# First-norm residual rows 0 to 3 scaled into side buffers and spilled in two transfers, with recounted spill waits

A Trainium2 kernel in raw Bass, reviewed for correctness before it was run.

## The reference

~~~python
import jax, jax.numpy as jnp
from jax import lax
import numpy as np
D_MODEL = 1024
BATCH = 1
SEQ = 1024
DEPTH = 1
GRID_W = 64
HEAD_DIM = 64
RW_HEADS = 4
RW_WIDTH = RW_HEADS * HEAD_DIM
RW_DECAY_RANK = 32
RW_ICLR_RANK = 32
RW_GATE_RANK = 64
RW_GN_EPS = 64e-5
NA_HEADS = 4
NA_WIDTH = NA_HEADS * HEAD_DIM
NA_WIN_ROWS = 8
NA_WIN_COLS = 16
MLA_HEADS = 8
MLA_Q_RANK = 256
MLA_KV_RANK = 128
MLA_NOPE_DIM = 64
MLA_ROPE_DIM = 32
MLA_V_DIM = 64
MLA_WIDTH = MLA_HEADS * MLA_V_DIM
ROPE_THETA = 10000.0
Q_BLOCK = 128
MIX_WIDTH = RW_WIDTH + NA_WIDTH + MLA_WIDTH
RW_IN = 3 * RW_WIDTH + 2 * RW_DECAY_RANK + 2 * RW_ICLR_RANK + RW_GATE_RANK
NA_IN = 3 * NA_WIDTH
MLA_IN = MLA_Q_RANK + MLA_KV_RANK + MLA_ROPE_DIM
IN_WIDTH = RW_IN + NA_IN + MLA_IN
D_FF = -(-8 * D_MODEL // (3 * 256)) * 256
DN_ALPHA = (2 * DEPTH) ** 0.25
DN_BETA = (8 * DEPTH) ** -0.25
LN_EPS = 1e-5
RMS_EPS = 1e-6
NEG_INF = -1e30
kernel_name = "hybrid_rwkv7_natten2d_mla_encoder"
def layer_norm(x, g, b):
    xf = x.astype(jnp.float32)
    mu = xf.mean(-1, keepdims=True)
    var = jnp.square(xf - mu).mean(-1, keepdims=True)
    return ((xf - mu) * lax.rsqrt(var + LN_EPS) * g + b).astype(x.dtype)
def rms_norm(x, g):
    xf = x.astype(jnp.float32)
    return (xf * lax.rsqrt(jnp.square(xf).mean(-1, keepdims=True) + RMS_EPS) * g).astype(x.dtype)
def rope_tables(T):
    inv_freq = jnp.power(ROPE_THETA, -jnp.arange(0, MLA_ROPE_DIM, 2, dtype=jnp.float32) / MLA_ROPE_DIM)
    ang = jnp.arange(T, dtype=jnp.float32)[:, None] * inv_freq[None, :]
    return jnp.cos(ang), jnp.sin(ang)
def apply_rope(x, cos, sin):
    x1, x2 = jnp.split(x, 2, axis=-1)
    return jnp.concatenate([x1 * cos - x2 * sin, x2 * cos + x1 * sin], -1).astype(x.dtype)
def centred_token_shift(p, mu):
    zero = jnp.zeros_like(p[:, :1])
    prev = jnp.concatenate([zero, p[:, :-1]], 1)
    nxt = jnp.concatenate([p[:, 1:], zero], 1)
    return p + mu[0] * (prev - p) + mu[1] * (nxt - p)
def wkv7_scan(r, decay, k, v, a, b, inclusive):
    B, T, H, N = r.shape
    xs = tuple(jnp.moveaxis(t.astype(jnp.float32), 1, 0) for t in (r, decay, k, v, a, b))
    def step(S, inp):
        r_t, w_t, k_t, v_t, a_t, b_t = inp
        sa = jnp.einsum('bhvk,bhk->bhv', S, a_t)
        S_new = S * w_t[:, :, None, :] + sa[..., None] * b_t[:, :, None, :] + v_t[..., None] * k_t[:, :, None, :]
        y = jnp.einsum('bhvk,bhk->bhv', S_new if inclusive else S, r_t)
        return S_new, y
    S0 = jnp.zeros((B, H, N, N), jnp.float32)
    _, ys = lax.scan(step, S0, xs)
    return jnp.moveaxis(ys, 0, 1)
def rwkv7_mixer(p, mu, w0, w2, a0, a2, g2, k_k, k_a, r_k, gn_g, gn_b):
    B, T, _ = p.shape
    f32 = jnp.float32
    p = centred_token_shift(p, mu)
    W, Rd, Ra = RW_WIDTH, RW_DECAY_RANK, RW_ICLR_RANK
    r, k, v, wd, ad, gd = jnp.split(p, [W, 2 * W, 3 * W, 3 * W + 2 * Rd, 3 * W + 2 * Rd + 2 * Ra], -1)
    wd = wd.reshape(B, T, 2, Rd)
    ad = ad.reshape(B, T, 2, Ra)
    log_w = -jax.nn.softplus(-(w0 + jnp.einsum('btdr,drc->btdc', jnp.tanh(wd), w2))) - 0.5
    decay = jnp.exp(-jnp.exp(log_w.astype(f32)))
    iclr = jax.nn.sigmoid(a0 + jnp.einsum('btdr,drc->btdc', ad, a2))
    gate = jax.nn.sigmoid(gd) @ g2
    def heads(t):
        return t.reshape(*t.shape[:-1], RW_HEADS, HEAD_DIM)
    kk = heads(k * k_k).astype(f32)
    kk = kk / jnp.maximum(jnp.sqrt(jnp.sum(kk * kk, -1, keepdims=True)), 1e-12)
    k_dir = heads(k[:, :, None, :] * (1.0 + (iclr - 1.0) * k_a))
    a_h = heads(iclr).astype(f32)
    dec_h = heads(decay)
    rh, vh = heads(r), heads(v)
    y_fwd = wkv7_scan(rh, dec_h[:, :, 0], k_dir[:, :, 0], vh, -kk, kk * a_h[:, :, 0], True)
    def flip(t):
        return jnp.flip(t, 1)
    y_bwd = flip(wkv7_scan(flip(rh), flip(dec_h[:, :, 1]), flip(k_dir[:, :, 1]), flip(vh),
                           flip(-kk), flip(kk * a_h[:, :, 1]), False))
    y = y_fwd + y_bwd
    mu_y = y.mean(-1, keepdims=True)
    var_y = jnp.square(y - mu_y).mean(-1, keepdims=True)
    yn = ((y - mu_y) * lax.rsqrt(var_y + RW_GN_EPS)).reshape(B, T, W) * gn_g + gn_b
    bonus = jnp.sum(rh.astype(f32) * k_dir[:, :, 0].astype(f32) * r_k, -1, keepdims=True) * vh.astype(f32)
    out = (yn + bonus.reshape(B, T, W)) * gate
    return out.astype(p.dtype)
def neighbourhood_attention(p, rpb):
    B, T, _ = p.shape
    rows = T // GRID_W
    kr = min(NA_WIN_ROWS, rows)
    kc = NA_WIN_COLS
    q, k, v = jnp.split(p, 3, -1)
    grid = lambda t: t.reshape(B, rows, GRID_W, NA_HEADS, HEAD_DIM)
    q, k, v = grid(q), grid(k), grid(v)
    i = jnp.arange(rows)
    row_start = jnp.clip(i - kr // 2, 0, rows - kr)
    key_rows = row_start[:, None] + jnp.arange(kr)[None, :]
    j = jnp.arange(GRID_W)
    col_start = jnp.clip(j - kc // 2, 0, GRID_W - kc)
    col_mask = (j[None, :] >= col_start[:, None]) & (j[None, :] < col_start[:, None] + kc)
    kg = jnp.take(k, key_rows, axis=1)
    vg = jnp.take(v, key_rows, axis=1)
    s = jnp.einsum('biqhd,birkhd->bhiqrk', q, kg).astype(jnp.float32) * (HEAD_DIM ** -0.5)
    dr = key_rows - i[:, None] + (NA_WIN_ROWS - 1)
    dc = jnp.clip(j[None, :] - j[:, None] + (kc - 1), 0, 2 * kc - 2)
    bias = rpb[:, dr[:, None, :, None], dc[None, :, None, :]]
    s = jnp.where(col_mask[:, None, :], s + bias[None].astype(jnp.float32), NEG_INF)
    prob = jax.nn.softmax(s, axis=(-2, -1))
    o = jnp.einsum('bhiqrk,birkhd->biqhd', prob.astype(v.dtype), vg)
    return o.reshape(B, T, NA_WIDTH)
def mla_attention(p, q_norm_g, w_q_b, kv_norm_g, w_kv_b, cos, sin):
    B, T, _ = p.shape
    c_q, c_kv, k_pe = jnp.split(p, [MLA_Q_RANK, MLA_Q_RANK + MLA_KV_RANK], -1)
    q = (rms_norm(c_q, q_norm_g) @ w_q_b).reshape(B, T, MLA_HEADS, MLA_NOPE_DIM + MLA_ROPE_DIM)
    kv = (rms_norm(c_kv, kv_norm_g) @ w_kv_b).reshape(B, T, MLA_HEADS, MLA_NOPE_DIM + MLA_V_DIM)
    q_nope, q_pe = jnp.split(q, [MLA_NOPE_DIM], -1)
    k_nope, v = jnp.split(kv, [MLA_NOPE_DIM], -1)
    q_pe = apply_rope(q_pe, cos[:, None, :], sin[:, None, :])
    k_pe = apply_rope(k_pe, cos, sin)
    q = jnp.concatenate([q_nope, q_pe], -1)
    k = jnp.concatenate([k_nope, jnp.broadcast_to(k_pe[:, :, None, :], (B, T, MLA_HEADS, MLA_ROPE_DIM))], -1)
    scale = (MLA_NOPE_DIM + MLA_ROPE_DIM) ** -0.5
    nb = T // Q_BLOCK
    qb = jnp.moveaxis(q.reshape(B, nb, Q_BLOCK, MLA_HEADS, -1), 1, 0)
    def attend(q_blk):
        s = jnp.einsum('bqhd,bkhd->bhqk', q_blk, k).astype(jnp.float32) * scale
        prob = jax.nn.softmax(s, axis=-1)
        return jnp.einsum('bhqk,bkhd->bqhd', prob.astype(v.dtype), v)
    o = lax.map(attend, qb)
    return jnp.moveaxis(o, 0, 1).reshape(B, T, MLA_WIDTH)
def setup_inputs(seed: int = 0) -> dict:
    key = jax.random.key(seed)
    ks = list(jax.random.split(key, 40))
    f32 = jnp.float32
    L = DEPTH
    def nrm(idx, shape, scale):
        return jax.random.normal(ks[idx], shape, f32) * scale
    return {
        "x": nrm(0, (BATCH, SEQ, D_MODEL), 1.0),
        "ln_in_g": 1.0 + nrm(1, (D_MODEL,), 0.05),
        "ln_in_b": nrm(2, (D_MODEL,), 0.02),
        "w_in": nrm(3, (L, D_MODEL, IN_WIDTH), D_MODEL ** -0.5),
        "rw_mu": jax.random.uniform(ks[4], (L, 2, RW_IN), f32, 0.0, 0.5),
        "rw_w0": jax.random.uniform(ks[5], (L, 2, RW_WIDTH), f32, -6.0, -1.0),
        "rw_w2": nrm(6, (L, 2, RW_DECAY_RANK, RW_WIDTH), 0.1),
        "rw_a0": nrm(7, (L, 2, RW_WIDTH), 0.1),
        "rw_a2": nrm(8, (L, 2, RW_ICLR_RANK, RW_WIDTH), 0.1),
        "rw_g2": nrm(9, (L, RW_GATE_RANK, RW_WIDTH), RW_GATE_RANK ** -0.5),
        "rw_k_k": 0.85 + nrm(10, (L, RW_WIDTH), 0.05),
        "rw_k_a": 1.0 + nrm(11, (L, RW_WIDTH), 0.05),
        "rw_r_k": nrm(12, (L, RW_HEADS, HEAD_DIM), 0.1),
        "rw_gn_g": 1.0 + nrm(13, (L, RW_WIDTH), 0.05),
        "rw_gn_b": nrm(14, (L, RW_WIDTH), 0.02),
        "na_rpb": nrm(15, (L, NA_HEADS, 2 * NA_WIN_ROWS - 1, 2 * NA_WIN_COLS - 1), 0.1),
        "mla_q_norm_g": 1.0 + nrm(16, (L, MLA_Q_RANK), 0.05),
        "mla_w_q_b": nrm(17, (L, MLA_Q_RANK, MLA_HEADS * (MLA_NOPE_DIM + MLA_ROPE_DIM)), MLA_Q_RANK ** -0.5),
        "mla_kv_norm_g": 1.0 + nrm(18, (L, MLA_KV_RANK), 0.05),
        "mla_w_kv_b": nrm(19, (L, MLA_KV_RANK, MLA_HEADS * (MLA_NOPE_DIM + MLA_V_DIM)), MLA_KV_RANK ** -0.5),
        "w_out": nrm(20, (L, MIX_WIDTH, D_MODEL), DN_BETA * MIX_WIDTH ** -0.5),
        "ln1_g": 1.0 + nrm(21, (L, D_MODEL), 0.05),
        "ln1_b": nrm(22, (L, D_MODEL), 0.02),
        "w_ffn_gate": nrm(23, (L, D_MODEL, D_FF), D_MODEL ** -0.5),
        "w_ffn_up": nrm(24, (L, D_MODEL, D_FF), D_MODEL ** -0.5),
        "w_ffn_down": nrm(25, (L, D_FF, D_MODEL), DN_BETA * D_FF ** -0.5),
        "ln2_g": 1.0 + nrm(26, (L, D_MODEL), 0.05),
        "ln2_b": nrm(27, (L, D_MODEL), 0.02),
    }
def reference(x, ln_in_g, ln_in_b, w_in, rw_mu, rw_w0, rw_w2, rw_a0, rw_a2, rw_g2, rw_k_k, rw_k_a,
              rw_r_k, rw_gn_g, rw_gn_b, na_rpb, mla_q_norm_g, mla_w_q_b, mla_kv_norm_g, mla_w_kv_b,
              w_out, ln1_g, ln1_b, w_ffn_gate, w_ffn_up, w_ffn_down, ln2_g, ln2_b):
    B, T, _ = x.shape
    cos, sin = rope_tables(T)
    h = layer_norm(x, ln_in_g, ln_in_b)
    for l in range(DEPTH):
        p = h @ w_in[l]
        p_rw, p_na, p_mla = jnp.split(p, [RW_IN, RW_IN + NA_IN], -1)
        o_rw = rwkv7_mixer(p_rw, rw_mu[l], rw_w0[l], rw_w2[l], rw_a0[l], rw_a2[l], rw_g2[l],
                           rw_k_k[l], rw_k_a[l], rw_r_k[l], rw_gn_g[l], rw_gn_b[l])
        o_na = neighbourhood_attention(p_na, na_rpb[l])
        o_mla = mla_attention(p_mla, mla_q_norm_g[l], mla_w_q_b[l], mla_kv_norm_g[l], mla_w_kv_b[l], cos, sin)
        mix = jnp.concatenate([o_rw.astype(h.dtype), o_na.astype(h.dtype), o_mla.astype(h.dtype)], -1) @ w_out[l]
        h = layer_norm(DN_ALPHA * h + mix, ln1_g[l], ln1_b[l])
        ff = (jax.nn.silu(h @ w_ffn_gate[l]) * (h @ w_ffn_up[l])) @ w_ffn_down[l]
        h = layer_norm(DN_ALPHA * h + ff, ln2_g[l], ln2_b[l])
    return h
_drawn_inputs = setup_inputs
def setup_inputs(seed=0):
    import zlib
    import numpy as np
    out = dict(_drawn_inputs(seed))
    spreads = {}
    factors = {'rw_w2': 8.0,
     'rw_a0': 8.0,
     'rw_k_k': 45.276,
     'rw_k_a': 7.073,
     'rw_r_k': 3.642,
     'rw_gn_g': 21.827,
     'rw_gn_b': 64.0,
     'na_rpb': 43.491,
     'mla_q_norm_g': 8.0,
     'mla_kv_norm_g': 8.0,
     'ln1_b': 2.715,
     'ln2_b': 3.12}
    for name, (base, spread) in spreads.items():
        noise = np.random.default_rng([zlib.crc32(name.encode()), seed]).standard_normal(out[name].shape)
        drawn = base * np.exp(spread * noise) if base else spread * noise
        out[name] = __import__('jax').numpy.asarray(drawn.astype(out[name].dtype))
    for name, factor in factors.items():
        out[name] = (out[name] * factor).astype(out[name].dtype)
    return out
~~~

## The kernel before

This version passed the check below.

Parts that the change does not touch are left out, as marked.

~~~python
from contextlib import ExitStack
import concourse.bass as bass
from concourse import mybir
F32 = mybir.dt.float32
F32R = mybir.dt.float32r
ALU = mybir.AluOpType
ACT = mybir.ActivationFunctionType
AX = mybir.AxisListType
ds = bass.ds
P = 128
T = 1024
D = 1024
NT = T // P
KT = D // P
HALF = 512
NH = T // HALF
D_FF = 2816
FT = D_FF // P
LN_EPS, RMS_EPS, GN_EPS = 1e-5, 1e-6, 64e-5
ALPHA = 2 ** 0.25
DECAY_SCALE = 0.6065306597126334
M_R, M_K, M_V, M_LORA, M_GATE, M_NQ, M_NK, M_CQ, M_CKV = 0, 2, 4, 6, 7, 8, 10, 12, 14
NM = 15
NSHIFT = 8
PW = T + 2
LEVELS = 5
C_ID, C_HEADS, C_ONES, C_REC_F, C_REC_B, C_BEFORE_F, C_BEFORE_B, C_LV = 0, 1, 2, 3, 4, 5, 6, 7
C_LVT = C_LV + LEVELS - 1
C_COLS = C_LVT + LEVELS - 1
C_OWN, C_BLOCK = C_COLS + 1, C_COLS + 2
NC = C_COLS + 3
PARAMS = {}
# ... lines 33 to 40 left out
NPAR = _params()
HF = FT // 2
IN_BANKS = ((0, 2, 1, 3, 4, 5, 6, 7), (1, 3, 4, 5, 6, 7, 4, 5))
NORMED_BY_ACT, NORMED_BY_DVE = (0, 1, 4, 6), (2, 3, 5, 7)
TURNED_BY_DVE = [(1, 1), (1, 4), (1, 7)]
TURNED_BY_ACT = [(hf, k) for hf in range(NH) for k in range(KT) if (hf, k) not in TURNED_BY_DVE]
IN_TURNS = (len(TURNED_BY_ACT), len(TURNED_BY_DVE))
RING = [(phase, f, w) for phase in range(3) for f in range(HF) for w in range(2)]
SPLITS = [p for r in RING for p in ([r, (3, r[1], 0)] if r[0] == 2 and r[2] else [r])]
STEPS = list(dict.fromkeys(p[:2] for p in SPLITS))
LEFT_AT = {p: n + 1 for n, p in enumerate(SPLITS)}
RIGHT_AT = {p: n + 1 for n, p in enumerate(STEPS)}
RING_AT = {p: n for n, p in enumerate(RING)}
NSLOTS = 4
TURN_BANKS = (1, 5, 3, 7)
FF = [(0, 1), (0, 2), (1, 1), (1, 2)] + [(f, p) for p in (3, 5, 6, 7, 4) for f in range(2)]
FF += [(2, p) for p in (2, 5, 1, 6, 3, 7)]
FF += [(f - (p == 4), p) for f in range(3, FT) for p in (1, 4, 5, 2, 6, 3, 7)] + [(FT - 1, 4)]
FF_AT = {p: n + 1 for n, p in enumerate(FF)}
NPARTS = 7
OPERAND_AT = {1: 4, 2: 8, 3: 12, 5: 14, 6: 16, 7: 18, 4: 20}
KEPT = 10
BACK = FT - KEPT
# ... lines 64 to 69 left out
NDR, NDC = 15, 31
HOPS = [(kind, m) for m in range(1, 5) for kind in ("G", "GT", "D", "E")] + [(kind, 0) for kind in ("G5", "D5", "G6", "D6")]
BESIDE = {0: ("R1-",), 1: ("tok0-",), 2: ("U1-",), 3: ("A1+",), 4: ("U0-",), 5: ("Y1-",), 7: ("A0+",), 8: ("Y0-",),
          9: ("S0-",), 10: ("V0",), 11: ("KR1",), 12: ("S1-",), 13: ("V1",), 14: ("tok1",), 15: ("KR0",), 16: ("R0",),
          17: ("AX1",), 18: ("AX0",)}
TOGETHER = ("G6", "D6")
ONCE = {n: (("gate", "rk")[n // 2 % 2], n // 4, n % 2) for n in range(8)}
# ... lines 77 to 90 left out
PLAN = plan()
LEVEL_JOBS = {kind for kind, _ in HOPS}
ACT_JOBS = [j for j in PLAN if j[0] in ("A", "G", "GT", "D", "G5", "D5", "G6", "tok", "V", "AX", "U", "gate")]
DVE_JOBS = [j for j in PLAN if j[0] in ("A", "E", "D5", "D6", "KR", "R", "S", "Y", "rk")]
DONE_AT = {j: n + 1 for n, j in enumerate(PLAN)}
ACT_AT = {j: n + 1 for n, j in enumerate(ACT_JOBS)}
DVE_AT = {j: n + 1 for n, j in enumerate(DVE_JOBS)}
LEV_AT = {(d, m, i): 8 * i + 2 * (m - 1) + d + 1 for i in range(NT) for m in range(1, 5) for d in range(2)}
XT_AT = {(d, m, i): 20 * i + 2 * (m - 1) + d + 1 for i in range(NT) for m in range(1, 5) for d in range(2)}
XTC_AT = {(d, m, i): 10 * i + 2 * (m - 1) + d + 1 for i in range(NT) for m in range(1, 5) for d in range(2)}
TURNED_AT = {(d, i): 10 * i + d + 9 for i in range(NT) for d in range(2)}
FIRST_HALF_AT = {i: 20 * i + 12 for i in range(NT)}
TURNED_OWN_AT = {i: 20 * i + 16 for i in range(NT)}
OTHER_HALF_AT = {i: 20 * i + 20 for i in range(NT)}
# ... lines 105 to 128 left out
BANKS, PREVIOUS = bank_plan()
# ... lines 130 to 143 left out
def hybrid_encoder(nc, a, out):
    with ExitStack() as ctx:
        def sb(name, cols, dt=F32):
            return ctx.enter_context(nc.sbuf_tensor(name, [P, cols], dt))
        def sem(name):
            return ctx.enter_context(nc.semaphore(name))
        resid_dram = nc.dram_tensor("resid_spill", (P, NT * D), F32, kind="Internal").ap()
        act_dram = nc.dram_tensor("act_spill", (P, BACK * T), F32, kind="Internal").ap()
        na_dram = nc.dram_tensor("na_scales", (2, 2 * T), F32, kind="Internal").ap()
        inv_dram = nc.dram_tensor("mla_scales", (2, T), F32, kind="Internal").ap()
# ... lines 154 to 174 left out
        ident = cst(C_ID)
        resid = reg(X0, 8192).rearrange("p (t c) -> p t c", t=NT)
        mix = reg(MIX0, 8192).rearrange("p (m t) -> p m t", m=8)
        proj = reg(PR0, NM * PW).rearrange("p (m t) -> p m t", m=NM)
        v_na = reg(VN0, 2048).rearrange("p (t c) -> p t c", t=NT)
        NSLOT = 2
# ... lines 181 to 197 left out
        NU = 32
        Q_UNIT, K_UNIT, V_UNIT, G_UNITS = 2, 9, 12, list(range(14, 29, 2))
# ... lines 200 to 202 left out
        def window(row):
            first = min(max(row - 4, 0), 8)
            return first, first - row + 7
        rope_sb = reg(HT0, T)
# ... lines 207 to 213 left out
        NE = 4
# ... lines 215 to 221 left out
        SUMMED = 4
        e_sums = [reg(X0 + 6144, T), reg(WK0 + 3200, T)]
        g_max = stats[:, 136:152].rearrange("p (b c) -> p b c", b=2)
        HEADS = 8
        MLA_SCALE = 96 ** -0.5
# ... lines 227 to 242 left out
        V_BANKS = (2, 3, 0, 1)
# ... lines 244 to 250 left out
        PRODS = (3, 6, 8, 10)
# ... lines 252 to 268 left out
        X = [heads4() for d in range(2)]
# ... lines 270 to 299 left out
        NTILES = 48
# ... lines 301 to 306 left out
        W_OUT_AT = (44 * 1024, 45 * 1024, guard_at + 1792, 16 * 1024, 17 * 1024, 18 * 1024, 19 * 1024, 46 * 1024)
        W_OUT_EARLY = (3, 4, 5, 6)
        ROUNDED = W_OUT_EARLY
        FIRST_ROWS = 3
# ... lines 311 to 313 left out
        w_out_lo = {k: [rounded(f"w_out_lo{k}_{n}", W_OUT_AT[k] + HALF * n, HALF) for n in range(2)] for k in ROUNDED}
        mix_rounded = rounded("mix_rounded", MIX0 + 1024 * ROUNDED[0], 1024 * len(ROUNDED)).rearrange(
            "p (k t) -> p k t", k=len(ROUNDED))
        def rows_raw(t):
            return mix[:, ROUNDED[0]:ROUNDED[-1] + 1, t * P:t * P + P]
        def rows_hi(t):
            return mix_rounded[:, :, (t - FIRST_ROWS) * P:(t - FIRST_ROWS) * P + P]
        def rows_lo(t):
            return mix_rounded[:, :, t * P:t * P + P]
        def raw_place(k, n):
            return reg(W_OUT_AT[k] + HALF * n, HALF)
        def place_of(k, hf):
            return 1 - hf if k in (5, 6) else hf
        def w_out_half(k, hf):
            at = W_OUT_AT[k] + HALF * (1 - hf if k in (5, 6) else hf)
            return reg(at, HALF)
        ln1_rows = [part_of(n, 0, 1024) for n in (48, 49)]
        raw_gate, raw_up = ([reg(1024 * (20 + 2 * b + n), 1024) for b in range(2)] for n in range(2))
        part_ring = [[rounded(f"part{n}_{part}", 1024 * (36 + (n + 1) % NPARTS) + HALF * j, HALF) for j, part in enumerate(("hi", "lo"))]
                     for n in range(NPARTS)]
        h_raw = [reg(1024 * at, 4096) for at in (24, 8)]
        b_first, b_second = ([h_raw[hf][:, 2048 * n:2048 * n + 2048] for hf in range(2)] for n in range(2))
        H_PLACES = {1: ((28, 29), (30, 31)), 2: ((32, 33), (34, 35)), 3: ((12, 13), (14, 15)), 5: ((16, 17), (18, 19)),
                    6: ((44, 45), (46, 47)), 7: ((8, 9), (0, 1)), 4: ((10, 11), (24, 25))}
        h_part = {p: [[rounded(f"h{p}_{part}{i}", 1024 * at[i], 1024) for i in range(2)] for part, at in
                      zip(("hi", "lo"), H_PLACES[p])] for p in H_PLACES}
        T_SUMS = {5: b_first[1], 6: b_second[1], 7: b_first[0], 4: b_second[0]}
        summand = reg(1024 * 43, 1024).rearrange("p (b c) -> p b c", b=2)
        def mixed_bank(t):
            return 0 if t == 2 else 4 + 2 * (t % 2)
        ACT_PLACES = (2, 3, 26, 27, 4, 5, 6, 7, 48, 49)
        BACK_PLACES = (32, 33, 34, 35, 44, 45, 46, 47, 12, 13, 14, 15)
        RESID_PLACES = (8, 9, 10, 11, 24, 25, 0, 1)
# ... lines 347 to 355 left out
        NBOTH = 3
# ... lines 357 to 388 left out
        psum = ctx.enter_context(nc.psum_tensor("psum", [P, 8, HALF], F32))
# ... lines 390 to 407 left out
        dve, pool_own = sem("dve_own"), sem("pool_own")
        var_ready, sd_ready, norm_ready = sem("var_ready"), sem("sd_ready"), sem("norm_ready")
        ln_tr, h_tmp_ready, h_hi_ready, h_lo_ready = sem("ln_tr"), [sem("h_tmp_a"), sem("h_tmp_v")], sem("h_hi_ready"), sem("h_lo_ready")
        resid_ready, spilled = sem("resid_ready"), sem("spilled")
        weights_in = [sem(f"weights_in{s}") for s in range(4)]
        p_hi_ready, p_lo_ready, wv_hi_ready, wv_lo_ready = (sem("p_hi_ready"), sem("p_lo_ready"), sem("wv_hi_ready"),
# ... lines 414 to 451 left out
        def computed(eng, job):
            eng.wait_ge(job_done, DONE_AT[job])
        gn_mean, gn_centred, gn_sq, gn_var, gn_ms, gn_sd, o_rw = (
            sem("gn_mean"), sem("gn_centred"), sem("gn_sq"), sem("gn_var"), sem("gn_ms"), sem("gn_sd"), sem("o_rw"))
        w_out_in, resid_in, rows1_in = [sem(f"w_out_in{k}") for k in range(4)], sem("resid_in"), sem("rows1_in")
        mixed, sum1, spilled1 = sem("mixed"), sem("sum1"), sem("spilled1")
        w_out_used, out_hi_ready, out_lo_ready = sem("w_out_used"), sem("out_hi_ready"), sem("out_lo_ready")
        part_hi, part_lo, block_sums, part_copied, part_added = (sem("part_hi"), sem("part_lo"), sem("block_sums"),
                                                                 sem("part_copied"), sem("part_added"))
        t_sums, first_sums, act_out = sem("t_sums"), sem("first_sums"), sem("act_out")
        wd_one_in, wd_both_in = [sem(f"wd_one_in{b}") for b in range(2)], [sem(f"wd_both_in{b}") for b in range(NBOTH)]
        ff_done, silu_ready, ff_ready = sem("ff_done"), sem("silu_ready"), sem("ff_ready")
        left_hi_ready, right_hi_ready, left_lo_ready, right_lo_ready = (
            sem("left_hi_ready"), sem("right_hi_ready"), sem("left_lo_ready"), sem("right_lo_ready"))
# ... lines 466 to 491 left out
        def right_summed(eng, step):
            phase, f = step
            eng.wait_ge(right_sums, {1: max(2, 3 * f + 1), 2: 3 * HF + f + 1, 3: min(3 * f + 5, 3 * HF)}[phase])
        def one_count(phase, f):
            return 16 * ((phase // 2) * ((HF + 1 - f % 2) // 2) + f // 2 + 1)
# ... lines 497 to 499 left out
        def _(sp):
            for t in range(4):
                sp.dma_start(resid[:, t, :], a["x"][t]).then_inc(rows_in_place[t], 16)
            sp.dma_start(ident, a["consts"][:, 0:P]).then_inc(ident_in, 16)
            for s in range(NSLOT):
                sp.dma_start(w_raw[s], a["w_in"][s]).then_inc(weights_in[s], 16)
            for t in range(4, NT):
                sp.dma_start(resid[:, t, :], a["x"][t]).then_inc(late_rows_in[t // 2 - 2], 16)
            sp.dma_start(consts[:, P:], a["consts"][:, P:]).then_inc(const_in, 16)
            sp.dma_start(wv_raw, a["w_nv"]).then_inc(wv_in, 16)
# ... lines 510 to 578 left out
            for k in W_OUT_EARLY:
                sp.dma_start(w_out_half(k, 0), a["w_out"][k, :, 0:HALF]).then_inc(w_out_in[0], 16)
            sp.wait_ge(out_v, len(DVE_JOBS))
            sp.dma_start(reg(W_OUT_AT[7], 1024), a["w_out"][7]).then_inc(w_out_in[1], 16)
            for k in W_OUT_EARLY:
                sp.dma_start(w_out_half(k, 1), a["w_out"][k, :, HALF:1024]).then_inc(w_out_in[2], 16)
            for k in range(2):
                sp.dma_start(reg(W_OUT_AT[k], 1024), a["w_out"][k]).then_inc(w_out_in[3], 16)
            sp.dma_start(reg(X0, 8192), resid_dram).then_inc(resid_in, 16)
            for f in range(2):
                sp.dma_start(raw_gate[f], a["w_gate"][f]).then_inc(weights_in[f], 16)
                sp.dma_start(raw_up[f], a["w_up"][f]).then_inc(weights_in[2 + f], 16)
            sp.wait_ge(gn_ms, 2)
            for b in range(2):
                sp.dma_start(ln1_rows[b], a["rows"][2 + b:3 + b, :].partition_broadcast(P)).then_inc(rows1_in, 16)
            def put_residual(t, n):
                sp.wait_ge(resid_ready, NT + t + n)
                sp.dma_start(resid_dram[:, 1024 * t:1024 * (t + n)], reg(1024 * t, 1024 * n)).then_inc(spilled1, 16)
            put_residual(0, 4)
            def put_out(f):
                sp.wait_ge(ff_ready, count_at(2, f, 1))
                sp.wait_ge(first_sums, f // 2 + 1)
                sp.dma_start(act_dram[:, T * f:T * f + T], part_of(ACT_PLACES[f % KEPT], 0, T)).then_inc(act_out, 16)
            for f in range(2, FT):
                if 5 <= f <= NT:
                    sp.wait_ge(spilled1, 16 * (f - 4))
                    put_residual(f - 1, 1)
                sp.wait_ge(part_lo, FF_AT[f - 2, 7])
                sp.dma_start(raw_gate[f % 2], a["w_gate"][f]).then_inc(weights_in[f % 2], 16)
                sp.wait_ge(part_lo, FF_AT[f - 2, 4])
                sp.dma_start(raw_up[f % 2], a["w_up"][f]).then_inc(weights_in[2 + f % 2], 16)
                if f % 2 == 0 and 0 <= f - 4 < BACK:
                    if f > 4:
                        sp.wait_ge(act_out, 16 * (f - 4))
                    put_out(f - 4)
                    put_out(f - 3)
            def load_one(phase, f):
                d = 0 if phase == 0 else 1024
                sp.dma_start(wd_one[f % 2], a["w_down"][f, :, d:d + 1024]).then_inc(wd_one_in[f % 2], 16)
            def load_both(f):
                sp.dma_start(wd_both[f % NBOTH].rearrange("p d f c -> p (d f c)"), a["w_down"][f]).then_inc(wd_both_in[f % NBOTH], 16)
            def both_used(f):
                sp.wait_ge(right_lo_ready, RIGHT_AT[1, f])
                right_summed(sp, (3, f))
            def bring_back(f):
                sp.dma_start(reg(1024 * BACK_PLACES[f], T), act_dram[:, T * f:T * f + T]).then_inc(rows_in_place[f // 4], 16)
            sp.wait_ge(part_lo, FF_AT[FT - 2, 7])
            load_one(0, 0)
            sp.wait_ge(part_lo, FF_AT[FT - 2, 4])
            load_one(0, 1)
            sp.wait_ge(act_out, 16 * BACK)
            sp.wait_ge(spilled1, 16 * 5)
            sp.wait_ge(ff_done, FF_AT[FT - 1, 2])
            for f in range(4):
                bring_back(f)
            sp.wait_ge(right_lo_ready, RIGHT_AT[0, 0])
            load_one(0, 2)
            sp.wait_ge(ff_done, FF_AT[FT - 1, 6])
            for f in range(4, 8):
                bring_back(f)
            sp.wait_ge(right_lo_ready, RIGHT_AT[0, 1])
            load_one(0, 3)
            sp.wait_ge(ff_done, FF_AT[FT - 1, 3])
            for f in range(8, 10):
                bring_back(f)
            sp.wait_ge(ff_done, FF_AT[FT - 1, 4])
            for f in range(4, HF):
                sp.wait_ge(right_lo_ready, RIGHT_AT[0, f - 2])
# ... lines 647 to 652 left out
                if f >= 5:
                    for t in ((f - 5,) if f < 9 else range(2 * f - 14, 2 * f - 12)):
                        sp.dma_start(resid2[t], resid_dram[:, 1024 * t:1024 * t + 1024]).then_inc(resid2_in, 16)
                if f == 9:
                    load_both(1)
# ... lines 658 to 676 left out
        def _(pool):
# ... lines 678 to 686 left out
            for t in range(NT):
                pool.wait_ge(ln_tr, 8 * (t // 4 + 1))
                own.add(pool.tensor_tensor(resid[:, t, :], resid[:, t, :], g_row, ALU.mult))
                own.wait()
                pool.tensor_tensor(resid[:, t, :], resid[:, t, :], b_row, ALU.add).then_inc(resid_ready, 1)
            pool.wait_ge(resid_ready, NT)
            pool.dma_start(resid_dram, reg(X0, 8192)).then_inc(spilled, 16)
            def ones(b):
                pool.memset(k_hi[b][96:97, :].bitcast(F32), 1.0).then_inc(k_ones, 1)
# ... lines 696 to 763 left out
                if i:
                    pool.wait_ge(xt_full, OTHER_HALF_AT[i - 1])
                for m in range(1, 5):
                    for d in range(2):
                        level(d, m, i)
                    for d in range(2):
                        turned_full(d, m, i)
                pool.wait_ge(xt_full, XT_AT[1, 4, i])
                own_blocks(X, Xcs[i % 2], 1, i)
                own_blocks(Xt, Xtcs[i % 2], 0, i)
                own_blocks(X, Xcs[i % 2], 0, i)
            pool.wait_ge(rows1_in, 32)
            for t in range(NT):
                pool.wait_ge(ln_tr, 2 * KT + 8 * (t // 4 + 1))
                if t >= 4:
                    pool.wait_ge(ff_done, FF_AT[t - 1, 1])
                own.add(pool.tensor_tensor(resid[:, t, :], resid[:, t, :], ln1_rows[0], ALU.mult))
                own.wait()
                pool.tensor_tensor(resid[:, t, :], resid[:, t, :], ln1_rows[1], ALU.add).then_inc(resid_ready, 1)
        @block.scalar
        def _(act):
            def sd_in(n):
                act.wait_ge(var_ready, 2 * n + 1)
                act.activation(sd[:, 2 * n:2 * n + 2], mv[:, 2 * n:2 * n + 2, 1], ACT.Sqrt).then_inc(sd_ready, 1)
            def normalise_in(t):
                act.wait_ge(var_ready, 2 * (t // 2) + 2)
                act.activation(resid[:, t, :], resid[:, t, :], ACT.Identity, bias=less_means[:, t:t + 1],
                               scale=rs[:, t:t + 1]).then_inc(norm_act, 1)
            def p_hi(j):
# ... lines 793 to 796 left out
            def turn_in(hf, k):
                if 8 * hf + k >= 4:
                    act.wait_ge(h_lo_ready, 8 * hf + k - 3)
                act.wait_ge(ln_tr, 8 * hf + k + 1)
                act.activation(h_tmp[k % 4], bank(IN_BANKS[hf][k]), ACT.Identity,
                               bias=pcol("ln_in_b", k), scale=pcol("ln_in_g", k)).then_inc(h_tmp_ready[0], 1)
# ... lines 803 to 949 left out
            DECAYS_AT = {(0, 6): 0, (1, 2): 1, (1, 7): 2, (1, NT): 3}
# ... lines 951 to 1038 left out
            def part_to_hi(f, p):
                if FF_AT[f, p] > NPARTS:
                    act.wait_ge(ff_done, FF_AT[f, p] - NPARTS)
                if p in (1, 2):
                    gate_loaded(act, f)
# ... lines 1044 to 1049 left out
                if FF_AT[f, p] == NPARTS:
                    act.wait_ge(o_rw, 2)
                act.activation(part_ring[(FF_AT[f, p] - 1) % NPARTS][0], raw[:, at:at + HALF], ACT.Copy).then_inc(part_hi, 1)
            def sd1(hf):
                act.wait_ge(var_ready, NT + hf + 1)
                act.activation(sd[:, 4 * hf:4 * hf + 4], mv[:, 4 * hf:4 * hf + 4, 1], ACT.Sqrt).then_inc(sd_ready, 1)
            def turned(hf, n):
                k = (n + 4 * hf) % KT
                act.wait_ge(ln_tr, 2 * KT + 8 * hf + n + 1)
                if hf == 0:
                    act.activation(h_raw[0][:, HALF * k:HALF * k + HALF], bank(n % 4), ACT.Identity,
                                   bias=pcol("ln1_b", k), scale=pcol("ln1_g", k)).then_inc(h_tmp_ready[0], 1)
                else:
                    act.activation(h_raw[1][:, HALF * k:HALF * k + HALF], bank(TURN_BANKS[n % 4]), ACT.Identity,
                                   bias=pcol("ln1_b", k), scale=pcol("ln1_g", k)).then_inc(h_tmp_ready[0], 1)
            def turned_hi(hf, n):
                k = (n + 4 * hf) % KT
                act.wait_ge(h_tmp_ready[n % 2], IN_TURNS[n % 2] + 4 * hf + n // 2 + 1)
                p = (1 + k // 4, 3)[hf]
                act.activation(h_part[p][0][k % 4 // 2][:, HALF * (k % 2):HALF * (k % 2) + HALF], h_raw[hf][:, HALF * k:HALF * k + HALF],
                               ACT.Copy).then_inc(h_hi_ready, 1)
            def sum_hi(p, i):
                act.wait_ge(t_sums, {5: 0, 6: 2, 7: 4, 4: 6}[p] + i + 1)
                if p == 7:
                    act.wait_ge(h_lo_ready, 2 * KT + 12 + i + 1)
                elif p == 4:
                    act.wait_ge(h_lo_ready, 2 * KT + 14 + i + 1)
                act.activation(h_part[p][0][i], T_SUMS[p][:, 1024 * i:1024 * i + 1024], ACT.Copy).then_inc(h_hi_ready, 1)
            def copy_part(f, n):
                x, y = 4 * (f % 2), 4 * (f % 2) + 1
                if n == 0:
                    act.wait_ge(ff_done, FF_AT[f, 1])
                    if f < 2:
                        act.wait_ge(spilled1, 16)
                    elif f < 4:
                        act.wait_ge(h_lo_ready, 2 * KT + OPERAND_AT[4])
                    elif f < KEPT:
                        act.wait_ge(spilled1, 16 * min(f - 2, 5))
                    else:
                        act.wait_ge(act_out, 32 * ((f - KEPT) // 2 + 1))
                    ins = act.activation(act_half(f, 0), bank(x), ACT.Copy)
                elif n == 1:
                    act.wait_ge(ff_done, FF_AT[f, 3 if f < 2 else 5])
                    if f >= 2:
                        act.wait_ge(ff_ready, count_at(2, f - 2, 0))
                    ins = act.activation(summand[:, f % 2], bank(y), ACT.Copy)
                else:
                    act.wait_ge(ff_done, FF_AT[f, 6])
                    ins = act.activation(act_half(f, 1), bank(x), ACT.Copy)
                ins.then_inc(part_copied, 1)
# ... lines 1100 to 1102 left out
            def round_rows(t):
                if t < 2 * FIRST_ROWS:
                    act.wait_ge(w_out_used, len(ROUNDED))
                else:
                    act.wait_ge(mixed, t - FIRST_ROWS + 1)
# ... lines 1108 to 1160 left out
            def left_hi(p):
# ... lines 1162 to 1166 left out
                else:
                    act.wait_ge(ff_done, FF_AT[FT - 1, 1])
                if phase == 0:
                    act_kept(act, f, w)
# ... lines 1171 to 1173 left out
            def right_hi(step):
# ... lines 1175 to 1179 left out
                else:
                    act.wait_ge(ff_done, FF_AT[FT - 1, 5])
                if phase == 0:
                    act.wait_ge(wd_one_in[f % 2], one_count(0, f))
# ... lines 1184 to 1223 left out
        def _(v):
            own = Chain(v, dve)
            def stats_in(t, j):
                if t < 4:
                    v.wait_ge(rows_in_place[t], 16)
                else:
                    v.wait_ge(late_rows_in[t // 2 - 2], 32)
                own.add(v.bn_stats(bn[:, t, 6 * j:6 * j + 6], resid[:, t, j * HALF:(j + 1) * HALF]))
                if j:
                    own.wait()
# ... lines 1234 to 1243 left out
            def normalise_in(t):
                v.tensor_scalar(resid[:, t, :], resid[:, t, :], mv[:, t, 0:1], rs[:, t:t + 1],
                                ALU.subtract, ALU.mult).then_inc(norm_ready, 1)
            def turn_in(hf, k):
                v.wait_ge(h_lo_ready, 8 * hf + k - 3)
                v.wait_ge(ln_tr, 8 * hf + k + 1)
                v.tensor_scalar(h_tmp[k % 4], bank(IN_BANKS[hf][k]), pcol("ln_in_g", k),
                                pcol("ln_in_b", k), ALU.mult, ALU.add).then_inc(h_tmp_ready[1], 1)
# ... lines 1252 to 1356 left out
            for hp in range(2):
                v.wait_ge(bias_in[hp], 32)
                own.add(v.scalar_tensor_tensor(out=na_bias[hp], in0=na_bias[hp], scalar=8.0, in1=limit, op0=ALU.mult, op1=ALU.min))
            own.wait()
            v.wait_ge(vproj_done, NT)
# ... lines 1362 to 1396 left out
            for n in range(NU):
# ... lines 1398 to 1402 left out
                v.tensor_tensor_reduce(out=na_s[:, b], in0=bank(n % 3),
                                       in1=na_bias[hp][:, dr:dr + 8, :].rearrange("p r c -> p (r c)"),
                                       scale=-0.125, scalar=3e38, op0=ALU.add, op1=ALU.min,
                                       accum_out=na_max[:, b:b + 1]).then_inc(na_s_biased, 1)
                if n == 9:
# ... lines 1408 to 1463 left out
            SCANS_AT = {(0, 3): 0, (0, 5): 1, (1, 4): 2, (1, 7): 3}
            CENTRES_AT = {(0, 4): 0, (0, 7): 1, (1, 5): 2, (1, 7): 3}
# ... lines 1466 to 1640 left out
            for hp in range(2):
# ... lines 1642 to 1649 left out
                own.wait()
                v.tensor_tensor(y_out[:, hp], At[:, hp], gate_o[hp], ALU.mult).then_inc(o_rw, 1)
            def variances(t):
                for j in range(2):
                    own.add(v.bn_stats(bn[:, t, 6 * j:6 * j + 6], resid[:, t, j * HALF:(j + 1) * HALF]))
                own.wait()
                own.add(v.bn_aggr(mv[:, t, :], bn[:, t, :]))
                own.wait()
            def normalise1(hf):
# ... lines 1659 to 1661 left out
                for t in range(4 * hf, 4 * hf + 4):
                    v.tensor_scalar(resid[:, t, :], resid[:, t, :], mv[:, t, 0:1], rs[:, t:t + 1],
                                    ALU.subtract, ALU.mult).then_inc(norm_ready, 1)
            def turned(hf, n):
                k = (n + 4 * hf) % KT
                v.wait_ge(ln_tr, 2 * KT + 8 * hf + n + 1)
                b = TURN_BANKS[n % 4] if hf else n % 4
                v.tensor_scalar(h_raw[hf][:, HALF * k:HALF * k + HALF], bank(b), pcol("ln1_g", k), pcol("ln1_b", k),
                                ALU.mult, ALU.add).then_inc(h_tmp_ready[1], 1)
            def turned_lo(hf, n):
                k = (n + 4 * hf) % KT
                p = (1 + k // 4, 3)[hf]
                v.wait_ge(h_hi_ready, 2 * KT + 8 * hf + n + 1)
                cols = slice(HALF * (k % 2), HALF * (k % 2) + HALF)
                v.tensor_tensor(h_part[p][1][k % 4 // 2][:, cols], h_raw[hf][:, HALF * k:HALF * k + HALF],
                                h_part[p][0][k % 4 // 2][:, cols], ALU.subtract).then_inc(h_lo_ready, 1)
            def part(ap, i):
                return ap[:, 1024 * i:1024 * i + 1024]
            def sum5(i):
                v.wait_ge(h_tmp_ready[0], IN_TURNS[0] + 8)
                v.wait_ge(h_tmp_ready[1], IN_TURNS[1] + 8)
                v.tensor_tensor(part(b_first[1], i), part(b_first[1], i), part(b_first[0], i), ALU.subtract).then_inc(t_sums, 1)
            def sum6(i):
                v.wait_ge(t_sums, i + 1)
                v.wait_ge(h_lo_ready, 2 * KT + 12)
                v.tensor_tensor(part(b_second[1], i), part(b_second[1], i), part(b_first[1], i), ALU.subtract).then_inc(t_sums, 1)
            def sum7(i):
                v.wait_ge(t_sums, 2 + i + 1)
                v.tensor_tensor(part(b_first[0], i), part(b_second[1], i), part(b_first[0], i), ALU.subtract).then_inc(t_sums, 1)
            def sum4(i):
                v.tensor_tensor(part(b_second[0], i), part(b_second[0], i), part(b_second[1], i), ALU.subtract).then_inc(t_sums, 1)
            def sum_lo(p, i):
                v.wait_ge(h_hi_ready, 2 * KT + OPERAND_AT[p] - 1 + i)
                if p == 7:
                    v.wait_ge(spilled1, 16)
                elif p == 4:
                    v.wait_ge(h_lo_ready, 2 * KT + OPERAND_AT[7])
                v.tensor_tensor(h_part[p][1][i], part(T_SUMS[p], i), h_part[p][0][i], ALU.subtract).then_inc(h_lo_ready, 1)
            def part_to_lo(f, p):
                raw = {1: raw_gate, 6: raw_gate, 2: raw_gate, 3: raw_gate, 7: raw_gate, 5: raw_up, 4: raw_up}[p][f % 2]
                at = 0 if p in (1, 5, 6) else HALF
                hi, lo = part_ring[(FF_AT[f, p] - 1) % NPARTS]
                v.wait_ge(part_hi, FF_AT[f, p])
                v.tensor_tensor(lo, raw[:, at:at + HALF], hi, ALU.subtract).then_inc(part_lo, 1)
            def block_sum(f, n):
                a11, a12 = raw_gate[f % 2][:, 0:HALF], raw_gate[f % 2][:, HALF:1024]
                a21, a22 = raw_up[f % 2][:, 0:HALF], raw_up[f % 2][:, HALF:1024]
# ... lines 1709 to 1723 left out
            def add_part(f, n):
                x, y, z = (4 * (f % 2) + i for i in range(3))
                if n == 0:
                    v.wait_ge(ff_done, FF_AT[f, 2])
                    v.wait_ge(part_copied, count_at(3, f, 0))
                    ins = v.tensor_tensor(act_half(f, 0), bank(z), act_half(f, 0), ALU.add)
                elif n == 1:
                    v.wait_ge(ff_done, FF_AT[f, 5 if f < 2 else 3])
                    v.wait_ge(part_copied, count_at(3, f, 2))
                    ins = v.tensor_tensor(act_half(f, 1), bank(y), act_half(f, 1), ALU.add)
                else:
                    v.wait_ge(ff_done, FF_AT[f, 7])
                    v.wait_ge(part_copied, count_at(3, f, 1))
                    ins = v.tensor_tensor(summand[:, f % 2], bank(x), summand[:, f % 2], ALU.add)
                ins.then_inc(part_added, 1)
            def less_part(f):
                v.wait_ge(ff_done, FF_AT[f, 5])
                v.wait_ge(part_copied, count_at(3, f, 1))
                own.add(v.tensor_tensor(summand[:, f % 2], bank(4 * f + 1), summand[:, f % 2], ALU.subtract))
            def times_up(f, hf):
# ... lines 1744 to 1747 left out
                else:
                    v.wait_ge(ff_done, FF_AT[f, 4])
                    v.tensor_tensor(act_half(f, 0), bank(4 * (f % 2)), act_half(f, 0), ALU.mult).then_inc(ff_ready, 1)
            def first_sum(f):
                v.wait_ge(ff_ready, count_at(2, f, 0))
                v.tensor_tensor(act_half(f - 1, 1), act_half(f - 1, 1), act_half(f, 1), ALU.add).then_inc(first_sums, 1)
            def lesser_rows(t):
                v.wait_ge(out_hi_ready, 2 * len(ROUNDED) + t - FIRST_ROWS + 1)
                v.tensor_tensor(rows_lo(t), rows_raw(t), rows_hi(t), ALU.subtract).then_inc(out_lo_ready, 1)
            for j, k in enumerate(ROUNDED):
# ... lines 1758 to 1763 left out
            for t in range(NT):
# ... lines 1765 to 1770 left out
                v.wait_ge(mixed, t + 1)
                v.scalar_tensor_tensor(out=halves(resid[:, t]), in0=halves(resid[:, t]), scalar=ALPHA,
                                       in1=psum[:, b:b + 2, :], op0=ALU.mult, op1=ALU.add).then_inc(sum1, 1)
                v.wait_ge(sum1, t + 1)
# ... lines 1775 to 1863 left out
            def sums_of_left(f):
# ... lines 1865 to 1867 left out
                v.wait_ge(first_sums, first_of(f) // 2 + 1)
                v.wait_ge(ff_done, FF_AT[FT - 1, 7])
                v.tensor_tensor(sum2_left(f), s1, a11, ALU.subtract).then_inc(left_sums, 1)
                if f < HF - 1:
# ... lines 1872 to 2018 left out
        def _(pe):
            pe.wait_ge(ident_in, 16)
            def normed(t):
                if t in NORMED_BY_ACT:
                    pe.wait_ge(norm_act, NORMED_BY_ACT.index(t) + 1)
                else:
                    pe.wait_ge(norm_ready, NORMED_BY_DVE.index(t) + 1)
            def turn_in(hf, ts, ks):
                for k in ks:
                    for t in ts:
                        mm = pe.transpose(psum[:, IN_BANKS[hf][k], P * (t % 4):P * (t % 4) + P],
                                          resid[:, t, k * P:(k + 1) * P], ident)
                    if t % 4 == 3:
                        mm.then_inc(ln_tr, 1)
            def first_project(hf, b, k):
                pe.wait_ge(p_lo_ready, b + 1)
# ... lines 2035 to 2120 left out
            for j, tiles_of in enumerate(((0, 1), (2,))):
                pe.wait_ge(nrm_sd, j + 1)
                for hf in range(NH):
                    for n, m in enumerate(tiles_of):
                        mm = pe.matmul(bank(4 + 2 * j + hf), cst(C_ONES), lat_sq[m][:, hf * HALF:(hf + 1) * HALF],
                                       start=(n == 0), stop=(n == len(tiles_of) - 1))
                    mm.then_inc(ms_done, 1)
            for t in range(2, NT):
# ... lines 2129 to 2347 left out
            for job in PLAN[2:]:
# ... lines 2349 to 2487 left out
                mm.then_inc(job_done, 1)
            pe.wait_ge(out_a, len(ACT_JOBS))
            pe.wait_ge(out_v, len(DVE_JOBS))
            for hp in range(2):
                over_channels(2 * hp, cst(C_HEADS), y_out[:, hp]).then_inc(gn_mean, 1)
# ... lines 2493 to 2527 left out
            for t in range(FIRST_ROWS):
                for hf in range(NH):
                    mix_out(t, hf, (2, 7))
            pe.wait_ge(o_rw, 2)
            def turn1(hf, ns=range(KT)):
                pe.wait_ge(norm_ready, len(NORMED_BY_DVE) + 4 * hf + 4)
                for n in ns:
                    k = (n + 4 * hf) % KT
# ... lines 2536 to 2538 left out
                    for t in range(4):
                        mm = pe.transpose(psum[:, b, t * P:(t + 1) * P],
                                          resid[:, 4 * hf + t, k * P:(k + 1) * P], ident)
                    mm.then_inc(ln_tr, 1)
            for t in range(3):
                for hf in range(NH):
                    mm = mix_out(t, hf, range(2))
                mm.then_inc(mixed, 1)
            for t in range(3, NT):
                pe.wait_ge(sum1, t - 1)
                if t == 6:
                    turn1(0, range(4, KT))
                pe.wait_ge(out_lo_ready, 2 * len(ROUNDED) + t - FIRST_ROWS + 1)
                for hf in range(NH):
                    mix_rounded_out(t, hf)
# ... lines 2554 to 2557 left out
            def ff_product(f, p):
# ... lines 2559 to 2583 left out
                for i, (w, h) in enumerate(((hi, h_hi_p), (hi, h_lo_p), (lo, h_hi_p))):
                    if i == 2:
                        pe.wait_ge(part_lo, FF_AT[f, p])
                    for k in range(4):
                        mm = pe.matmul(bank({2: z, 3: y, 5: y}.get(p, x)), w[:, P * k:P * k + P],
                                       h[k // 2][:, HALF * (k % 2):HALF * (k % 2) + HALF],
                                       start=(fresh and i == 0 and k == 0), stop=(i == 2 and k == 3), skip_group_check=True)
                mm.then_inc(ff_done, 1)
            for f, p in FF[0:3]:
                ff_product(f, p)
# ... lines 2594 to 2717 left out
def kernel(**inputs):
# ... lines 2719 to 2722 left out
    aps = {n: nc.dram_tensor(f"in_{n}", v.shape, mybir.dt.from_np(v.dtype), kind="ExternalInput").ap()
           for n, v in arrays.items()}
    y = nc.dram_tensor("out_y", (NT, P, D), F32, kind="ExternalOutput").ap()
# ... lines 2726 to 2729 left out
~~~

## The change

After the first post-mix normalisation, the GpSimd engine no longer has to wait until rows 0 to 3 have been transposed before it applies the gain and bias. It writes the scaled rows to `rows_aside`, four blocks that later hold the second feed-forward operand, as soon as each row is normalised. The sync engine spills them in two transfers of two rows. The high parts of the operand can then be written once the first pair has left and the low parts once both have, and every later wait on `spilled1` is raised by one transfer.

~~~diff
--- before.py
+++ after.py
@@ -327,8 +327,9 @@
         def w_out_half(k, hf):
             at = W_OUT_AT[k] + HALF * (1 - hf if k in (5, 6) else hf)
             return reg(at, HALF)
         ln1_rows = [part_of(n, 0, 1024) for n in (48, 49)]
+        rows_aside = [reg(1024 * (32 + t), 1024) for t in range(4)]
         raw_gate, raw_up = ([reg(1024 * (20 + 2 * b + n), 1024) for b in range(2)] for n in range(2))
         part_ring = [[rounded(f"part{n}_{part}", 1024 * (36 + (n + 1) % NPARTS) + HALF * j, HALF) for j, part in enumerate(("hi", "lo"))]
                      for n in range(NPARTS)]
         h_raw = [reg(1024 * at, 4096) for at in (24, 8)]
@@ -590,19 +591,20 @@
                 sp.dma_start(raw_up[f], a["w_up"][f]).then_inc(weights_in[2 + f], 16)
             sp.wait_ge(gn_ms, 2)
             for b in range(2):
                 sp.dma_start(ln1_rows[b], a["rows"][2 + b:3 + b, :].partition_broadcast(P)).then_inc(rows1_in, 16)
-            def put_residual(t, n):
+            def put_residual(t, n, aside=0):
                 sp.wait_ge(resid_ready, NT + t + n)
-                sp.dma_start(resid_dram[:, 1024 * t:1024 * (t + n)], reg(1024 * t, 1024 * n)).then_inc(spilled1, 16)
-            put_residual(0, 4)
+                sp.dma_start(resid_dram[:, 1024 * t:1024 * (t + n)], reg(1024 * (t + aside), 1024 * n)).then_inc(spilled1, 16)
+            for t in (0, 2):
+                put_residual(t, 2, aside=32)
             def put_out(f):
                 sp.wait_ge(ff_ready, count_at(2, f, 1))
                 sp.wait_ge(first_sums, f // 2 + 1)
                 sp.dma_start(act_dram[:, T * f:T * f + T], part_of(ACT_PLACES[f % KEPT], 0, T)).then_inc(act_out, 16)
             for f in range(2, FT):
                 if 5 <= f <= NT:
-                    sp.wait_ge(spilled1, 16 * (f - 4))
+                    sp.wait_ge(spilled1, 16 * (f - 3))
                     put_residual(f - 1, 1)
                 sp.wait_ge(part_lo, FF_AT[f - 2, 7])
                 sp.dma_start(raw_gate[f % 2], a["w_gate"][f]).then_inc(weights_in[f % 2], 16)
                 sp.wait_ge(part_lo, FF_AT[f - 2, 4])
@@ -626,9 +628,9 @@
             load_one(0, 0)
             sp.wait_ge(part_lo, FF_AT[FT - 2, 4])
             load_one(0, 1)
             sp.wait_ge(act_out, 16 * BACK)
-            sp.wait_ge(spilled1, 16 * 5)
+            sp.wait_ge(spilled1, 16 * 6)
             sp.wait_ge(ff_done, FF_AT[FT - 1, 2])
             for f in range(4):
                 bring_back(f)
             sp.wait_ge(right_lo_ready, RIGHT_AT[0, 0])
@@ -772,12 +774,17 @@
                 own_blocks(X, Xcs[i % 2], 1, i)
                 own_blocks(Xt, Xtcs[i % 2], 0, i)
                 own_blocks(X, Xcs[i % 2], 0, i)
             pool.wait_ge(rows1_in, 32)
-            for t in range(NT):
-                pool.wait_ge(ln_tr, 2 * KT + 8 * (t // 4 + 1))
-                if t >= 4:
-                    pool.wait_ge(ff_done, FF_AT[t - 1, 1])
+            pool.wait_ge(o_rw, 2)
+            for t in range(4):
+                pool.wait_ge(norm_ready, len(NORMED_BY_DVE) + t + 1)
+                own.add(pool.tensor_tensor(rows_aside[t], resid[:, t, :], ln1_rows[0], ALU.mult))
+                own.wait()
+                pool.tensor_tensor(rows_aside[t], rows_aside[t], ln1_rows[1], ALU.add).then_inc(resid_ready, 1)
+            for t in range(4, NT):
+                pool.wait_ge(ln_tr, 2 * KT + 16)
+                pool.wait_ge(ff_done, FF_AT[t - 1, 1])
                 own.add(pool.tensor_tensor(resid[:, t, :], resid[:, t, :], ln1_rows[0], ALU.mult))
                 own.wait()
                 pool.tensor_tensor(resid[:, t, :], resid[:, t, :], ln1_rows[1], ALU.add).then_inc(resid_ready, 1)
         @block.scalar
@@ -1065,8 +1072,10 @@
             def turned_hi(hf, n):
                 k = (n + 4 * hf) % KT
                 act.wait_ge(h_tmp_ready[n % 2], IN_TURNS[n % 2] + 4 * hf + n // 2 + 1)
                 p = (1 + k // 4, 3)[hf]
+                if p == 2:
+                    act.wait_ge(spilled1, 16)
                 act.activation(h_part[p][0][k % 4 // 2][:, HALF * (k % 2):HALF * (k % 2) + HALF], h_raw[hf][:, HALF * k:HALF * k + HALF],
                                ACT.Copy).then_inc(h_hi_ready, 1)
             def sum_hi(p, i):
                 act.wait_ge(t_sums, {5: 0, 6: 2, 7: 4, 4: 6}[p] + i + 1)
@@ -1079,13 +1088,13 @@
                 x, y = 4 * (f % 2), 4 * (f % 2) + 1
                 if n == 0:
                     act.wait_ge(ff_done, FF_AT[f, 1])
                     if f < 2:
-                        act.wait_ge(spilled1, 16)
+                        act.wait_ge(spilled1, 32)
                     elif f < 4:
                         act.wait_ge(h_lo_ready, 2 * KT + OPERAND_AT[4])
                     elif f < KEPT:
-                        act.wait_ge(spilled1, 16 * min(f - 2, 5))
+                        act.wait_ge(spilled1, 16 * min(f - 1, 6))
                     else:
                         act.wait_ge(act_out, 32 * ((f - KEPT) // 2 + 1))
                     ins = act.activation(act_half(f, 0), bank(x), ACT.Copy)
                 elif n == 1:
@@ -1671,8 +1680,10 @@
             def turned_lo(hf, n):
                 k = (n + 4 * hf) % KT
                 p = (1 + k // 4, 3)[hf]
                 v.wait_ge(h_hi_ready, 2 * KT + 8 * hf + n + 1)
+                if p == 2:
+                    v.wait_ge(spilled1, 32)
                 cols = slice(HALF * (k % 2), HALF * (k % 2) + HALF)
                 v.tensor_tensor(h_part[p][1][k % 4 // 2][:, cols], h_raw[hf][:, HALF * k:HALF * k + HALF],
                                 h_part[p][0][k % 4 // 2][:, cols], ALU.subtract).then_inc(h_lo_ready, 1)
             def part(ap, i):
@@ -1692,9 +1703,9 @@
                 v.tensor_tensor(part(b_second[0], i), part(b_second[0], i), part(b_second[1], i), ALU.subtract).then_inc(t_sums, 1)
             def sum_lo(p, i):
                 v.wait_ge(h_hi_ready, 2 * KT + OPERAND_AT[p] - 1 + i)
                 if p == 7:
-                    v.wait_ge(spilled1, 16)
+                    v.wait_ge(spilled1, 32)
                 elif p == 4:
                     v.wait_ge(h_lo_ready, 2 * KT + OPERAND_AT[7])
                 v.tensor_tensor(h_part[p][1][i], part(T_SUMS[p], i), h_part[p][0][i], ALU.subtract).then_inc(h_lo_ready, 1)
             def part_to_lo(f, p):
~~~

## The check

The check is the build for the chip, then a run in the instruction-level simulator with its race detector on. The run must end, and the outputs must be finite and agree with the reference within bounds. The ways it can end:

A. it passes
B. a data race: two accesses to the same memory (SBUF, PSUM or DRAM) that nothing orders, a PSUM bank conflict among them
C. a semaphore race: a wait that different increments can meet, or an increment or clear that is not ordered with a wait and can change what the wait sees
D. deadlock or hang: instructions wait on each other for ever, whether the build finds the cycle, the simulator stops, or the run times out
E. NaN or inf turns up in an output or on the way
F. wrong values: finite, but they differ from the reference by more than the check allows
G. a read of memory that was never written or still holds another tile's data, or an access out of bounds
H. the build refuses the kernel: no space, an operand or instruction that the hardware rules do not allow, or a check of the builder such as low-precision accumulation
I. the chip stops the program with an error

## The review, before the run

**Layout.** `rows_aside[t]` is block 32+t. `H_PLACES[2]` is `((32, 33), (34, 35))`, so the high parts cover the source of the first spill and the low parts the source of the second. `turned_hi` and `turned_lo` overwrite these blocks for k = 4..7, so each needs the matching spill to have finished reading.

**GpSimd inputs.** `norm_ready` gets 4 increments from the input norm, then one per row. `len(NORMED_BY_DVE) + t + 1` therefore means row t is normalised. PE transposes and GpSimd now both only read resid rows 0..3, so dropping the `ln_tr` wait is safe. Rows 4..7 keep the old thresholds, 2·KT+16 and `FF_AT[t - 1, 1]`.

**Earlier tenants of 32..35.** The new `pool.wait_ge(o_rw, 2)` follows the last group-norm products. Mix weights used through t = 7 are unlikely here, because the old `turned_hi` could already write these blocks from t = 6. The omitted address lines leave some doubt.

**GpSimd to DMA.** `resid_ready` must reach NT+2 for the first spill and NT+4 for the second. Each row adds one, in order, after its bias add, and `own.wait()` separates multiply from add. Safe.

**Spill counts.** There are two transfers for rows 0..3 and four single rows, so 96 in all.
- SP waits 32, 48, 64 and 80 before rows 4..7, then `16 * 6`.
- `copy_part` for f = 4..7 waits 48, 64, 80 and 96, which matches rows 4..7.
- `copy_part` for f < 2, `sum_lo(7)` and `turned_lo` wait for 32, the sum of both early transfers. SP issues no third spill before seeing 32, so these waits are unambiguous.

**Deadlock.** ACT's new wait needs GpSimd rows 0 and 1, which need `rows1_in`, `o_rw` and `normalise1(0)`. DVE issues all of its part before `turned_lo(0, 4)`. No cycle appears.

**Least trust: `act.wait_ge(spilled1, 16)` in `turned_hi`.** The two early transfers are issued by

`for t in (0, 2): put_residual(t, 2, aside=32)`

The only wait inside `put_residual` is on `resid_ready`. Nothing makes the second transfer wait for the first to complete. GpSimd finishes rows 2 and 3 without looking at `spilled1`, so both transfers can be in flight, each adding 16 to the same semaphore.

A total of 16 then does not identify the first transfer. It can be 10 engine completions from the first and 6 from the second, or all 16 from the second. The Trainium skill's page on DMA bandwidth and descriptors says this directly: completion is not FIFO per issuing engine, and two transfers in flight on one semaphore can satisfy the earlier one's count before it has landed. ACT could then write `h_part[2][0]` into blocks 32 and 33 while the first spill still reads them, corrupting the residual in DRAM.

No other wait closes this. ACT's preceding wait is on `h_tmp_ready`, which follows the transposes and not the spills.

The surrounding code avoids this pattern. The old version had one four-row transfer, and every later `put_residual` first waited for the full previous `spilled1` total. `act_out` pairs are only awaited in multiples of 32, and the early x rows use separate semaphores or complete pair totals. The new 16 is the first partial-total wait on two unordered increments in the shown code. A race detector should report that different increments can meet it. It might instead name the resulting overlap on blocks 32 and 33.

A second semaphore for the second pair, or `sp.wait_ge(spilled1, 16)` before issuing it, would fix this. So would making ACT wait for 32.

**Numerics.** The gain and bias operations and their order are unchanged, so values should agree if the ordering holds. Shapes are full [128, 1024] fp32 blocks, written before they are read.

Chances: A 14%, B 9%, C 71%, D 2%, E 0.5%, F 2%, G 0.5%, H 1%, I 0%.
Forecast: C.

## The result

The version failed with a semaphore race.

~~~text
SemaphoreRace: Activation (I-2870) waits for semaphore $219 spilled1 >= 16, which can be met by SP (I-393) (incremented it to 16) and also by SP (I-395) (incremented it to 32): on hardware the wait may pass after either.
~~~

## The repair

A later version passed the same check. Against the failing version:

~~~diff
--- before.py
+++ after.py
@@ -589,20 +589,21 @@
             for f in range(2):
                 sp.dma_start(raw_gate[f], a["w_gate"][f]).then_inc(weights_in[f], 16)
                 sp.dma_start(raw_up[f], a["w_up"][f]).then_inc(weights_in[2 + f], 16)
             sp.wait_ge(gn_ms, 2)
             for b in range(2):
                 sp.dma_start(ln1_rows[b], a["rows"][2 + b:3 + b, :].partition_broadcast(P)).then_inc(rows1_in, 16)
             def put_residual(t, n, aside=0):
                 sp.wait_ge(resid_ready, NT + t + n)
                 sp.dma_start(resid_dram[:, 1024 * t:1024 * (t + n)], reg(1024 * (t + aside), 1024 * n)).then_inc(spilled1, 16)
-            for t in (0, 2):
-                put_residual(t, 2, aside=32)
+            put_residual(0, 2, aside=32)
+            sp.wait_ge(spilled1, 16)
+            put_residual(2, 2, aside=32)
             def put_out(f):
                 sp.wait_ge(ff_ready, count_at(2, f, 1))
                 sp.wait_ge(first_sums, f // 2 + 1)
                 sp.dma_start(act_dram[:, T * f:T * f + T], part_of(ACT_PLACES[f % KEPT], 0, T)).then_inc(act_out, 16)
             for f in range(2, FT):
                 if 5 <= f <= NT:
                     sp.wait_ge(spilled1, 16 * (f - 3))
                     put_residual(f - 1, 1)
                 sp.wait_ge(part_lo, FF_AT[f - 2, 7])
~~~

## Why

The fault is a wait for a partial total on a semaphore that two transfers raise with nothing ordering them.

The failing version replaced the single four-row spill `put_residual(0, 4)` with:

`for t in (0, 2):`
`    put_residual(t, 2, aside=32)`

Each call waits on `resid_ready`, for NT + 2 and then NT + 4, and issues one DMA with `.then_inc(spilled1, 16)`. Those waits order each transfer after GpSimd's rows. They do not order the second transfer after the completion of the first. GpSimd finishes rows 2 and 3 without looking at `spilled1`, so both transfers can be in flight together.

In the same change, `turned_hi` gained a wait that means "the first spill is done":

`if p == 2:`
`    act.wait_ge(spilled1, 16)`

The tool's message fits this. I-393 takes the semaphore to 16 and I-395 takes it to 32, both from SP. The Activation wait for 16 "can be met by" either.

That wait can be identified from the code. The other Activation waits on `spilled1` in the shown code are `copy_part`'s: 32 for f < 2, and `16 * min(f - 1, 6)` for f from 4 to 9, which is never below 48. Of the Activation waits shown, only `turned_hi`'s is for 16. It does so for k = 4 to 7 in the first half. The message does not say which of these trips I-2870 is.

The wait protects blocks 32 and 33. They are the source of the first spill and the destination of `h_part[2][0]`. If part of the 16 comes from the second transfer, ACT may write there while the first transfer still reads.

The old version had no such place. One four-row transfer brought `spilled1` to 16, and SP saw that total before issuing the next spill. The new waits for 32 are also sound. They ask for the sum of both early transfers, and SP itself waits for `16 * (f - 3)`, which is 32 at f = 5, before the third.

The repair writes the two calls out and puts one line between them:

`sp.wait_ge(spilled1, 16)`

The second transfer is now issued only after the first has delivered all 16 increments, so a value of 16 can come from the first alone. This is a real ordering and cures the hazard; it does not merely silence the check. Writing the loop out as two calls only makes room for the wait.

The repair changes nothing else. The `aside` places, the `norm_ready` and `o_rw` waits in GpSimd, the raised counts in `copy_part`, `sum_lo` and the `bring_back` path, and the waits for 32 all stayed as they were. The repaired version passed with them.

Two other repairs would also follow from the counts, both not run: making `turned_hi` wait for 32, or giving the second pair its own semaphore and adjusting the waits that now count it on `spilled1`.

The evidence does not settle whether blocks 32 and 33 were overwritten too early in any run, since the tool stopped on the semaphore alone. It also does not show what the added wait costs in time.

## On a chip

Yes, it could do harm: ACT could overwrite blocks 32 and 33 while some DMA engines still read them for the first spill, and the residual in DRAM for rows 0 and 1 would be silently wrong. This rests on the code and on the Trainium skill's page "DMA: Bandwidth & Descriptors", which says that two DMAs in flight on one semaphore can satisfy the earlier one's count before it has finished, and reports stale data seen on trn2. How often ACT would arrive inside that window is not shown.

## The review in hindsight

The review forecast C and named the exact line, `act.wait_ge(spilled1, 16)` in `turned_hi`. The deciding step was to ask what holds the second transfer back: "The only wait inside `put_residual` is on `resid_ready`." It then checked that GpSimd does not look at `spilled1` either. Its three repairs all follow from the counts, and the second of them is the repair that passed.

One detail is overstated: that the 16 could be "all 16 from the second". Both transfers have 128 partitions on each side, so by the skill's rule each uses all 16 DMA engines. A semaphore increment lands only after every earlier write from its own engine, so on each engine the first transfer's increment precedes the second's. A mix is possible, for example eight engines finished with both transfers and eight with neither. That is enough for the fault, so the forecast is unaffected.

## What to carry to other kernels

When one DMA is split into several on the same semaphore, recheck every wait for less than the new total. For each such wait, check that no transfer beyond those it counts can start before that partial total has been reached. A wait on the data producer between two DMAs does not by itself order their completions. Wait for the earlier total before issuing the next one, wait for the full sum of the transfers in flight, or give each transfer in flight its own semaphore.
